# A change to a kernel

A Trainium2 kernel in Tile. Each change is traced through the code before it is run; then its result is given, and at the end why.

## The reference

~~~python
import math
import jax, jax.numpy as jnp
from jax import lax
import numpy as np
D_MODEL = 1024
BATCH = 1
SEQ = 1024
DEPTH = 1
CHUNK = 64
MIX_W = D_MODEL
FOX_W = MIX_W // 2
LRU_W = MIX_W - FOX_W
FOX_HEADS = 8
FOX_HD = FOX_W // FOX_HEADS
LRU_BLOCKS = 8
LRU_BW = LRU_W // LRU_BLOCKS
LRU_C = 8.0
CONV_K = 4
D_FF = 4 * D_MODEL
Q_BLOCK = 128
LN_EPS = 1e-5
DN_ALPHA = (2.0 * DEPTH) ** 0.25
DN_BETA = (8.0 * DEPTH) ** -0.25
Q_OFF = 0
K_OFF = Q_OFF + FOX_W
V_OFF = K_OFF + FOX_W
LX_OFF = V_OFF + FOX_W
LG_OFF = LX_OFF + LRU_W
FG_OFF = LG_OFF + LRU_W
IN_COLS = FG_OFF + FOX_HEADS
kernel_name = "fox_rglru_macaron_deepnorm_block"
def layer_norm(x, g, b):
    xf = x.astype(jnp.float32)
    mu = jnp.mean(xf, axis=-1, keepdims=True)
    var = jnp.mean(jnp.square(xf - mu), axis=-1, keepdims=True)
    y = (xf - mu) * lax.rsqrt(var + LN_EPS) * g.astype(jnp.float32) + b.astype(jnp.float32)
    return y.astype(x.dtype)
def swiglu(x, w_gate, w_up, w_down):
    return (jax.nn.silu(x @ w_gate) * (x @ w_up)) @ w_down
def forgetting_attention(q, k, v, fg_logit):
    seq = q.shape[1]
    scale = 1.0 / math.sqrt(FOX_HD)
    cum = jnp.cumsum(jax.nn.log_sigmoid(fg_logit.astype(jnp.float32)), axis=1)
    cum = cum.transpose(0, 2, 1)
    qh = q.transpose(0, 2, 1, 3)
    kh = k.transpose(0, 2, 1, 3)
    vh = v.transpose(0, 2, 1, 3)
    outs = []
    for i in range(seq // Q_BLOCK):
        q0, q1 = i * Q_BLOCK, (i + 1) * Q_BLOCK
        s = jnp.einsum('bhqd,bhkd->bhqk', qh[:, :, q0:q1], kh[:, :, :q1],
                       preferred_element_type=jnp.float32) * scale
        s = s + cum[:, :, q0:q1, None] - cum[:, :, None, :q1]
        mask = jnp.arange(q0, q1)[:, None] >= jnp.arange(q1)[None, :]
        s = jnp.where(mask, s, -1e30)
        p = jax.nn.softmax(s, axis=-1).astype(vh.dtype)
        outs.append(jnp.einsum('bhqk,bhkd->bqhd', p, vh[:, :, :q1]))
    return jnp.concatenate(outs, axis=1)
def causal_depthwise_conv(u, w, b):
    y = lax.conv_general_dilated(u, w[:, None, :], window_strides=(1,), padding=[(CONV_K - 1, 0)],
                                 dimension_numbers=('NWC', 'WIO', 'NWC'),
                                 feature_group_count=u.shape[-1])
    return y + b
def _lin_rec_combine(c1, c2):
    a1, b1 = c1
    a2, b2 = c2
    return a1 * a2, a2 * b1 + b2
def rg_lru(u, wa, ba, wx, bx, lam):
    bsz, seq, width = u.shape
    ub = u.reshape(bsz, seq, LRU_BLOCKS, LRU_BW)
    r = jax.nn.sigmoid(jnp.einsum('bshi,hij->bshj', ub, wa) + ba).reshape(bsz, seq, width)
    gi = jax.nn.sigmoid(jnp.einsum('bshi,hij->bshj', ub, wx) + bx).reshape(bsz, seq, width)
    log_a = -LRU_C * r.astype(jnp.float32) * jax.nn.softplus(-lam.astype(jnp.float32))
    a = jnp.exp(log_a)
    bterm = jnp.sqrt(-jnp.expm1(2.0 * log_a)) * (gi * u).astype(jnp.float32)
    _, h = lax.associative_scan(_lin_rec_combine, (a, bterm), axis=1)
    return h.astype(u.dtype)
def setup_inputs(seed: int = 0) -> dict:
    key = jax.random.key(seed)
    ks = iter(jax.random.split(key, 32))
    f32 = jnp.float32
    def nrm(shape, scale):
        return jax.random.normal(next(ks), shape, f32) * scale
    d_in, d_ff = D_MODEL ** -0.5, D_FF ** -0.5
    x = jax.random.normal(next(ks), (BATCH, SEQ, D_MODEL), f32)
    w_in = nrm((DEPTH, D_MODEL, IN_COLS), d_in)
    w_in = w_in.at[:, :, V_OFF:V_OFF + FOX_W].multiply(DN_BETA)
    a0 = jax.random.uniform(next(ks), (DEPTH, LRU_W), f32, 0.9, 0.999)
    p = a0 ** (1.0 / LRU_C)
    lru_lambda = jnp.log(p) - jnp.log1p(-p)
    return {
        "x": x,
        "ffn1_w_gate": nrm((DEPTH, D_MODEL, D_FF), d_in),
        "ffn1_w_up": nrm((DEPTH, D_MODEL, D_FF), d_in),
        "ffn1_w_down": nrm((DEPTH, D_FF, D_MODEL), d_ff * DN_BETA),
        "ln1_g": 1.0 + nrm((DEPTH, D_MODEL), 0.02),
        "ln1_b": nrm((DEPTH, D_MODEL), 0.02),
        "w_in": w_in,
        "b_forget": 3.0 + nrm((DEPTH, FOX_HEADS), 0.1),
        "conv_w": nrm((DEPTH, CONV_K, LRU_W), CONV_K ** -0.5),
        "conv_b": nrm((DEPTH, LRU_W), 0.02),
        "rg_wa": nrm((DEPTH, LRU_BLOCKS, LRU_BW, LRU_BW), LRU_BW ** -0.5),
        "rg_ba": nrm((DEPTH, LRU_BLOCKS, LRU_BW), 0.02),
        "rg_wx": nrm((DEPTH, LRU_BLOCKS, LRU_BW, LRU_BW), LRU_BW ** -0.5),
        "rg_bx": nrm((DEPTH, LRU_BLOCKS, LRU_BW), 0.02),
        "lru_lambda": lru_lambda,
        "w_out": nrm((DEPTH, MIX_W, D_MODEL), (MIX_W ** -0.5) * DN_BETA),
        "ln2_g": 1.0 + nrm((DEPTH, D_MODEL), 0.02),
        "ln2_b": nrm((DEPTH, D_MODEL), 0.02),
        "ffn2_w_gate": nrm((DEPTH, D_MODEL, D_FF), d_in),
        "ffn2_w_up": nrm((DEPTH, D_MODEL, D_FF), d_in),
        "ffn2_w_down": nrm((DEPTH, D_FF, D_MODEL), d_ff * DN_BETA),
        "ln3_g": 1.0 + nrm((DEPTH, D_MODEL), 0.02),
        "ln3_b": nrm((DEPTH, D_MODEL), 0.02),
    }
def reference(x, ffn1_w_gate, ffn1_w_up, ffn1_w_down, ln1_g, ln1_b, w_in, b_forget,
              conv_w, conv_b, rg_wa, rg_ba, rg_wx, rg_bx, lru_lambda, w_out,
              ln2_g, ln2_b, ffn2_w_gate, ffn2_w_up, ffn2_w_down, ln3_g, ln3_b):
    bsz, seq, _ = x.shape
    for l in range(DEPTH):
        x = layer_norm(DN_ALPHA * x + 0.5 * swiglu(x, ffn1_w_gate[l], ffn1_w_up[l], ffn1_w_down[l]),
                       ln1_g[l], ln1_b[l])
        z = x @ w_in[l]
        q = z[..., Q_OFF:Q_OFF + FOX_W].reshape(bsz, seq, FOX_HEADS, FOX_HD)
        k = z[..., K_OFF:K_OFF + FOX_W].reshape(bsz, seq, FOX_HEADS, FOX_HD)
        v = z[..., V_OFF:V_OFF + FOX_W].reshape(bsz, seq, FOX_HEADS, FOX_HD)
        fg = z[..., FG_OFF:FG_OFF + FOX_HEADS] + b_forget[l]
        fox = forgetting_attention(q, k, v, fg).reshape(bsz, seq, FOX_W)
        u = causal_depthwise_conv(z[..., LX_OFF:LX_OFF + LRU_W], conv_w[l], conv_b[l])
        rec = rg_lru(u, rg_wa[l], rg_ba[l], rg_wx[l], rg_bx[l], lru_lambda[l])
        lru = jax.nn.gelu(z[..., LG_OFF:LG_OFF + LRU_W]) * rec
        mix = jnp.concatenate([fox, lru], axis=-1) @ w_out[l]
        x = layer_norm(DN_ALPHA * x + mix, ln2_g[l], ln2_b[l])
        x = layer_norm(DN_ALPHA * x + 0.5 * swiglu(x, ffn2_w_gate[l], ffn2_w_up[l], ffn2_w_down[l]),
                       ln3_g[l], ln3_b[l])
    return x
_drawn_inputs = setup_inputs
def setup_inputs(seed=0):
    import zlib
    import numpy as np
    out = dict(_drawn_inputs(seed))
    spreads = {}
    factors = {'ln1_g': 2.671,
     'b_forget': 64.0,
     'rg_ba': 30.05,
     'rg_bx': 28.697,
     'ln2_g': 2.831,
     'ln2_b': 2.847,
     'ln3_g': 7.538,
     'ln3_b': 7.769}
    for name, (base, spread) in spreads.items():
        noise = np.random.default_rng([zlib.crc32(name.encode()), seed]).standard_normal(out[name].shape)
        drawn = base * np.exp(spread * noise) if base else spread * noise
        out[name] = __import__('jax').numpy.asarray(drawn.astype(out[name].dtype))
    for name, factor in factors.items():
        out[name] = (out[name] * factor).astype(out[name].dtype)
    return out
~~~

## The kernel

This version passes the check below. Parts that the changes do not touch are left out, as marked.

~~~python
import math
from contextlib import ExitStack, contextmanager
import concourse.bass as bass
import concourse.tile as tile
from concourse import mybir
from concourse._compat import with_exitstack
from concourse.masks import make_identity
F32 = mybir.dt.float32
F32R = mybir.dt.float32r
I32 = mybir.dt.int32
AF = mybir.ActivationFunctionType
ALU = mybir.AluOpType
PSUM = bass.MemoryType.PSUM
DRAM = bass.MemoryType.DRAM
P = 128
D = 1024
T = 1024
FF = 4096
KT = D // P
NT = T // P
H = 512
FOX = 512
HEADS = 8
Q_OFF, K_OFF, V_OFF, LX_OFF, LG_OFF, FG_OFF = 0, 512, 1024, 1536, 2048, 2560
ALPHA = 2.0 ** 0.25
EPS = 1e-5
VW = 256 + 2 * HEADS
PRODUCTS = {
# ... lines 29 to 36 left out
GELU_C = math.sqrt(2.0 / math.pi)
def f32(ap):
    return ap.bitcast(F32)
class Block:
    def __init__(self, ctx, tc):
# ... lines 42 to 44 left out
        def pool(name, bufs=1, **kw):
            return ctx.enter_context(tc.tile_pool(name=name, bufs=bufs, **kw))
# ... lines 47 to 52 left out
        self.ident = self.const.tile([P, P], F32, name="ident")
        make_identity(nc, self.ident)
        self.eps = self.const.tile([P, 1], F32, name="eps")
        nc.vector.memset(self.eps, EPS)
    @contextmanager
    def pool(self, name, bufs=1, **kw):
        with self.tc.tile_pool(name=self.nm(name), bufs=bufs, reuse_waits="tile", **kw) as p:
            yield p
    @contextmanager
    def banks(self):
        with self.pool("bank", 8, space=PSUM) as ps:
            yield lambda: ps.tile([P, H], F32, tag="b", name=self.nm("b"))
    def fetch(self, dst, src):
        if self.fetched is None:
            self.fetched = self.nc.sync.dma_start(dst, src)
        else:
            with self.tc.issue_after(self.fetched.ins):
                self.fetched = self.nc.sync.dma_start(dst, src)
    def row(self):
        return self.rowp.tile([P, D], F32, tag="row", name=self.nm("row"))
    def rows(self):
        r = {i: self.row() for i in (4, 5, 6, 7, 0, 1, 2, 3)}
        return [r[i] for i in range(NT)]
    def open_acc(self, src, half):
        if half == 0:
            self.acc = self.rows()
        for i in range(4 * half, 4 * half + 4):
            self.fetch(self.acc[i], src[i * P:(i + 1) * P, :])
            self.scale_acc(i)
    def scale_acc(self, i):
        self.nc.gpsimd.tensor_scalar(self.acc[i], self.acc[i], ALPHA, 1.0, op0=ALU.mult, op1=ALU.mult)
    @contextmanager
    def psum(self):
        with self.pool("psS", 2, space=PSUM) as self.psS, self.pool("psA", 4, space=PSUM) as self.psA:
            yield
    def nm(self, s):
        self.n += 1
        return f"{s}_{self.n}"
    def s_tile(self):
        return self.psS.tile([P, 2, H], F32, tag="s", name=self.nm("s"))
    def s_banks(self):
        s = self.s_tile()
        return iter([s[:, 0, :], s[:, 1, :]]).__next__
    def a_tile(self):
        return self.psA.tile([P, H], F32, tag="a", name=self.nm("a"))
    def raw(self, shape):
        return self.rawp.tile(shape, F32, tag="raw", name=self.nm("raw"))
    def split(self, src, shape, pool, tag):
        nc = self.nc
        hi = pool.tile(shape, F32R, tag=tag, name=self.nm("hi"))
        lo = pool.tile(shape, F32R, tag=tag, name=self.nm("lo"))
        nc.scalar.copy(hi, src)
        nc.vector.tensor_tensor(lo, src, f32(hi), ALU.subtract)
        return hi, lo
    def split_ws(self, src, k):
        hi, lo = (self.wsp.tile([P, 4 * VW], F32R, tag="ws", name=self.nm("w"))[:, 0:D].rearrange("p (k c) -> p k c", k=k) for _ in range(2))
        self.nc.scalar.copy(hi, src)
        self.nc.vector.tensor_tensor(lo, src, f32(hi), ALU.subtract)
        return hi, lo
    def mm3(self, out, lhs, rhs, first, last):
        mm = self.nc.tensor.matmul
        (ah, al), (bh, bl) = lhs, rhs
        mm(out, ah, bh, start=first, stop=False)
        mm(out, ah, bl, start=False, stop=False)
        mm(out, al, bh, start=False, stop=last)
    def open_xT(self, pool, half):
        self.xT[half] = [[pool.tile([P, 4, H], F32R, tag=f"w{2 * n + l}", name=self.nm("xT")) for l in range(2)] for n in range(2)]
    def x_parts(self, half, k):
        return tuple(t[:, k % 4, :] for t in self.xT[half][k // 4])
    def to_xT(self, i, in_s):
        nc = self.nc
        cols = slice((i % 4) * P, (i % 4 + 1) * P)
        bank = self.s_banks() if in_s else self.a_tile
        for half in range(2):
            xh, xl = (t[:, :, cols] for t in self.xT[i // 4][half])
            pt = self.transposed(self.acc[i], half, bank)
            nc.scalar.copy(xh, pt)
            self.mark = nc.vector.tensor_tensor(xl, pt, f32(xh), ALU.subtract)
        self.scale_acc(i)
    def load_gb(self, g, b, gb):
        for j, v in enumerate((g, b)):
            self.fetch(gb[:, j, :], bass.AP(tensor=v.tensor, offset=v.offset, ap=[[0, P], [1, D]]))
        self.nc.gpsimd.tensor_scalar(gb[:, 0, :], gb[:, 0, :], -1.0, 1.0, op0=ALU.mult, op1=ALU.mult)
        return gb
    def layer_norm(self, i, gb):
        nc, v = self.nc, self.nc.vector
        a = self.acc[i]
        st = self.small.tile([P, 2, 6], F32, tag="st", name=self.nm("st"))
        for j in range(2):
            v.bn_stats(st[:, j, :], a[:, j * H:(j + 1) * H])
        s = self.small.tile([P, 8], F32, tag="ln", name=self.nm("ln"))
        mv, sd, y, w = s[:, 0:2], s[:, 2:3], s[:, 3:4], s[:, 4:5]
        v.bn_aggr(mv, st)
        v.scalar_tensor_tensor(a, a, mv[:, 0:1], gb[:, 0, :], op0=ALU.subtract, op1=ALU.mult)
        nc.scalar.activation(sd, mv[:, 1:2], AF.Sqrt, bias=self.eps)
        v.tensor_scalar(w, mv[:, 1:2], EPS, 0.5, op0=ALU.add, op1=ALU.mult)
        v.reciprocal(y, sd)
        v.scalar_tensor_tensor(w, y, w, y, op0=ALU.mult, op1=ALU.mult)
        v.scalar_tensor_tensor(y, w, 1.5, y, op0=ALU.subtract, op1=ALU.mult)
        if i < NT - 1:
            nc.scalar.activation(a, a, AF.Copy, scale=y)
            nc.gpsimd.tensor_tensor(a, a, gb[:, 1, :], ALU.add)
        else:
            v.scalar_tensor_tensor(a, a, y, gb[:, 1, :], op0=ALU.mult, op1=ALU.add)
    def project(self, out, w, half, wsl=slice(0, P)):
        for k in range(KT):
            self.mm3(out, (w[0][:, k, wsl], w[1][:, k, wsl]), self.x_parts(half, k), k == 0, k == KT - 1)
    def down_tile(self, i, f_tiles, scale, halves=(0, 1)):
        ts = slice(i * P, (i + 1) * P)
        for d in halves:
            ds = slice(d * H, (d + 1) * H)
            pa = self.a_tile()
            for n, (h, w) in enumerate(f_tiles):
                self.mm3(pa, tuple(v[:, ts] for v in h), tuple(v[:, ds] for v in w), n == 0, n == len(f_tiles) - 1)
            self.nc.vector.scalar_tensor_tensor(self.acc[i][:, ds], pa, scale, self.acc[i][:, ds], op0=ALU.mult, op1=ALU.add)
    def down(self, f_tiles, scale, gb=None, after=None):
        for i in range(NT):
            self.down_tile(i, f_tiles, scale)
            if gb is not None:
                self.layer_norm(i, gb)
                if 2 <= i < 6:
                    after(i - 2)
        if gb is not None:
            for i in range(4, NT):
                after(i)
    def open_blocks(self, pool, names):
        for n in names:
            t = tuple(pool.tile([P, KT if n == "1" else 4, H], F32R, name=self.nm("A" + n)) for _ in range(2))
            if n == "1":
                self.A["11"] = tuple(v[:, 0:4, :] for v in t)
                self.A["12"] = tuple(v[:, 4:KT, :] for v in t)
            else:
                self.A[n] = t
    def transposed(self, rows, half, bank):
        pt = bank()
        for k in range(4):
            c = (4 * half + k) * P
            self.nc.tensor.transpose(pt[:, k * P:(k + 1) * P], rows[:, c:c + P], self.ident)
        return pt.rearrange("p (k t) -> p k t", t=P)
    def block_parts(self, name, j, src, eng=None):
        hi, lo = (t[:, :, j * P:(j + 1) * P] for t in self.A[name])
        self.nc.scalar.copy(hi, src)
        (eng or self.nc.vector).tensor_tensor(lo, src, f32(hi), ALU.subtract)
    def blocks_1(self, j, rows, bank):
        for half, name in enumerate(("11", "12")):
            self.block_parts(name, j, self.transposed(rows, half, bank))
    def blocks_2(self, rows, bank, tmp):
        nc, v = self.nc, self.nc.vector
        r1, r2 = rows[0:4], rows[4:NT]
        t21, s = [], []
        for j in range(4):
            t21.append(tmp())
            s.append(tmp())
            nc.scalar.copy(t21[j], self.transposed(r2[j], 0, bank))
            a22 = self.transposed(r2[j], 1, bank)
# ... lines 208 to 220 left out
    def gate_up(self, wg, wu, h_d, rows, bank, tp, wsp, aside=None):
        nc, v = self.nc, self.nc.vector
        A = self.A
        views = [w.rearrange("(k p) f -> p k f", p=P) for w in (wg, wu)]
        def block(dt=F32):
            return wsp.tile([P, 4, P], dt, tag="ws", name=self.nm("ws"))
        def weights(pair, n, w):
# ... lines 228 to 230 left out
            b21, b22 = r[:, 4:KT, 0:P], r[:, 4:KT, P:]
            def parts(src):
                hi, lo = block(F32R), block(F32R)
                nc.scalar.copy(hi, src)
                v.tensor_tensor(lo, src, f32(hi), ALU.subtract)
                return hi, lo
            def less(x, y):
                t = tp.tile([P, 4, P], F32, tag="t", name=self.nm("t"))
                v.tensor_tensor(t, x, y, ALU.subtract)
                return t
# ... lines 241 to 262 left out
        def halves(n):
            t = [self.row() for _ in range((n + 1) // 2)]
            return [t[k // 2][:, k % 2 * H:(k % 2 + 1) * H] for k in range(n)]
        class Matrix:
            def __init__(m):
                m.w = {}
                m.p1, m.p5 = halves(2)
            def product(m, n, a):
                x = bank()
                for k in range(4):
                    self.mm3(x, tuple(t[:, k, :] for t in m.w[n]), tuple(t[:, k, :] for t in A[a]), k == 0, k == 3)
                return x
            def one(m):
                nc.scalar.copy(m.p1, m.product("11", "11"))
            def two(m):
                v.tensor_tensor(m.c[0], m.product("21", "12"), m.p1, ALU.add)
            def five(m):
                nc.scalar.copy(m.p5, m.product("t1", "s1"))
            def six(m):
                v.tensor_tensor(m.u, m.product("t2", "s2"), m.p1, ALU.add)
                v.tensor_tensor(m.c[1], m.u, m.p5, ALU.add)
            def three(m):
                v.tensor_tensor(m.c[1], m.product("22", "s4"), m.c[1], ALU.add)
            def seven(m):
                v.tensor_tensor(m.u, m.product("t3", "s3"), m.u, ALU.add)
                v.tensor_tensor(m.c[3], m.u, m.p5, ALU.add)
            def four(m):
                v.tensor_tensor(m.c[2], m.product("t4", "22"), m.u, ALU.add)
            def four_alone(m):
                nc.scalar.copy(m.c[2], m.product("t4", "22"))
            def seven_four(m):
                m.seven()
                v.tensor_tensor(m.c[2], m.c[2], m.u, ALU.add)
        def silu(g):
            for t in g:
                nc.scalar.activation(t, t, AF.Silu)
        for pair in range(FF // P // 2):
# ... lines 300 to 332 left out
            else:
                for x in w:
                    list(x)
                for m in (gate, up):
                    for step in ("one", "two", "five", "six", "three", "seven", "four"):
                        getattr(m, step)()
                    if m is gate:
                        silu(gate.c)
            def finish(pair=pair, gate=gate, up=up, h=h, u=u, s5=s5):
                for x, y in zip(up.c, gate.c):
                    v.tensor_tensor(x, x, y, ALU.mult)
                a11, a12, a21, a22 = up.c
                v.tensor_tensor(s5, a11, a12, ALU.add)
                v.tensor_tensor(u[:, 0:H], a11, a22, ALU.add)
                v.tensor_tensor(u[:, H:], a21, a22, ALU.add)
                v.tensor_tensor(a21, a21, a11, ALU.subtract)
                v.tensor_tensor(a12, a12, a22, ALU.subtract)
                d = h_d[pair // 4][:, pair % 4].rearrange("r p t -> p r t")
                for n, t in enumerate((*h, u)):
                    nc.gpsimd.dma_start(d[:, 2 * n:2 * n + 2], t.rearrange("p (r t) -> p r t", r=2))
                return nc.gpsimd.dma_start(d[:, 6], s5)
# ... lines 354 to 359 left out
    def down_ffn(self, wd, h_d, ln, order, vp, wp, finish, src, hooks, tail, after=None):
        nc, v = self.nc, self.nc.vector
        NQ, last = FF // P // 8, len(order) - 1
        wd_v = wd.rearrange("(q two p) d -> two p q d", two=2, p=P)
        with self.pool("dn_gb") as gp, self.pool("dn_b") as bp, self.pool("dn_t", 3) as tp:
# ... lines 365 to 367 left out
            def load(slot):
                if slot >= NQ * len(order):
                    return
                n, q = divmod(slot, NQ)
                idx, (b, c, _), _ = PRODUCTS[order[n]]
                for name in (b, c):
                    if name and (name, q) not in blocks:
                        t = blocks[name, q] = homes[name].tile([P, 4, H], F32, tag=f"w{q}", name=self.nm("wd"))
                        j = int(name[1]) - 1
                        self.fetch(t, wd_v[int(name[0]) - 1][:, 4 * q:4 * q + 4, j * H:(j + 1) * H])
                raws[slot] = self.raw([P, 4, H])
                self.fetch(raws[slot], h_d[q][idx].rearrange("f p t -> p f t"))
            def parts(src):
                t = self.wsp.tile([P, 4 * VW], F32R, tag="ws", name=self.nm("ws"))
                hi, lo = t[:, 0:H], t[:, H:2 * H]
                nc.scalar.copy(hi, src)
                self.mark = v.tensor_tensor(lo, src, f32(hi), ALU.subtract)
                return hi, lo
            def operands(n, f):
                q, j = divmod(f, 4)
                b, c, op = PRODUCTS[order[n]][1]
                x = parts(raws[NQ * n + q][:, j, :])
                y = blocks[b, q][:, j, :]
                if c:
                    t = tp.tile([P, H], F32, tag="t", name=self.nm("t"))
                    (nc.gpsimd if n == last else v).tensor_tensor(t, y, blocks[c, q][:, j, :], op)
                    y = t
                return x, parts(y)
            def product(n, f, t, x, y):
                self.mm3(banks[n][t], tuple(p[:, t * P:(t + 1) * P] for p in x), y, f == 0, f == 4 * NQ - 1)
            def add(n, t, m, j, sign):
                a = self.acc[4 * m + t][:, j * H:(j + 1) * H]
                v.scalar_tensor_tensor(a, banks[n][t], 0.5 * sign, a, op0=ALU.mult, op1=ALU.add)
            def adds(n, t):
                return [lambda c=c: add(n, t, *c) for c in PRODUCTS[order[n]][2]]
            def norm(i):
                self.layer_norm(i, self.gb)
            def rest():
                with self.tc.issue_after(self.mark.ins):
                    finish()
            def open_gb():
                self.gb = self.load_gb(*ln, gp.tile([P, 2, D], F32, name=self.nm("gb")))
            tasks = {(0, 2): [rest], (0, 8): [lambda: self.open_acc(src, 0)], (3, 8): [open_gb]}
            tasks[1, 8] = [lambda: self.open_acc(src, 1)]
            for n in range(last):
                for t in range(4):
                    tasks[n + 1, 2 + t] = adds(n, t)
            for (n, f), g in hooks(norm).items():
                tasks.setdefault((n, f), []).extend(g)
            for slot in range(2):
                load(slot)
            for n in range(len(order)):
                if n % 2 == 0:
                    banks[n] = [self.a_tile() for _ in range(4)]
# ... lines 422 to 425 left out
                for f in range(4 * NQ):
                    held.append((f, *operands(n, f)))
                    if n < last or f < 4 * NQ - tail:
                        for t in range(4):
                            product(n, f, t, *held[-1][1:])
                        held = []
                    for g in tasks.get((n, f), []):
                        g()
                    if f % 4 == 3:
                        load(NQ * n + f // 4 + 2)
            for t in range(4):
                for f, x, y in held:
                    product(last, f, t, x, y)
                for g in adds(last, t):
                    g()
# ... lines 441 to 443 left out
    def log1p_exp_neg_abs(self, pool, x, shape):
        nc = self.nc
        e, z, z2, s = (pool.tile(shape, F32, name=self.nm("lp")) for _ in range(4))
        nc.scalar.activation(e, x, AF.Abs)
        nc.scalar.activation(e, e, AF.Exp, scale=-1.0)
# ... lines 449 to 458 left out
    def mixer_consts(self, conv_w, conv_b, wa, ba, wx, bx, lam, b_forget, w_in):
        nc, c = self.nc, self.const
        self.cw = c.tile([P, 4, 4], F32, name="cw")
# ... lines 462 to 464 left out
        for nme, v in (("cb", conv_b), ("hba", ba.rearrange("b j -> (b j)")), ("hbx", bx.rearrange("b j -> (b j)")), ("lam", lam)):
            t = c.tile([P, 4], F32, name=nme)
# ... lines 467 to 471 left out
        self.sp2 = c.tile([P, 4], F32, name="sp2")
        self.spm4 = c.tile([P, 4], F32, name="spm4")
# ... lines 474 to 479 left out
        self.gate_raw = c.tile([P, 2, P], F32, name="gate_raw")
        nc.gpsimd.memset(self.gate_raw, 0.0)
        self.bf = c.tile([P, HEADS], F32, name="bf")
        nc.gpsimd.dma_start(self.bf, bass.AP(tensor=b_forget.tensor, offset=b_forget.offset, ap=[[0, P], [1, HEADS]]))
        wr = c.tile([P, KT, HEADS], F32, name="wfr")
        nc.gpsimd.dma_start(wr, w_in.rearrange("(k p) f -> p k f", p=P)[:, :, FG_OFF:FG_OFF + HEADS])
        self.fgz = c.tile([P, HEADS, NT], F32, name="fgz")
        self.wf = wr
        self.tri = c.tile([P, P], F32, name="tri")
        self.ones = c.tile([P, P], F32, name="ones")
        nc.gpsimd.memset(self.ones, 1.0)
        nc.gpsimd.affine_select(self.tri, self.ones, pattern=[[1, P]], compare_op=ALU.is_ge, fill=0.0, base=0, channel_multiplier=-1)
    def gate_w(self, c, tp):
        raw = self.gate_raw
        for n, src in enumerate(self.gate_src):
            for b in range(2):
                self.nc.gpsimd.dma_start(raw[b * 64:(b + 1) * 64, n, b * 64:(b + 1) * 64], src[b, c])
        return self.split(raw, [P, 2, P], tp, "gw")
    def lru(self, c, half, s, tp, mix, state, between):
        nc, v = self.nc, self.nc.vector
        def tmp(tag, shape=(P, H), dt=F32):
            return tp.tile(list(shape), dt, tag=tag, name=self.nm(tag))
        zx = tp.tile([P, H + 3], F32, tag="zx", name=self.nm("zx"))
# ... lines 503 to 507 left out
        if half == 0:
            state["z"] = self.small.tile([P, 3], F32, tag="zc", name=self.nm("zc"))
# ... lines 510 to 514 left out
        nc.scalar.activation(g, g, AF.Tanh, scale=GELU_C)
# ... lines 516 to 543 left out
        if half == 0:
            state["h"] = self.small.tile([P, 1], F32, tag="hc", name=self.nm("hc"))
# ... lines 546 to 550 left out
    def forget(self):
# ... lines 552 to 566 left out
        ct = c.tile([n, P], F32, name="ct")
        v.tensor_copy(ct, pt[0:n, 0:P])
        self.cum_d = self.dram.tile([HEADS, T], F32, name="cum_d")
        nc.sync.dma_start(self.cum_d.rearrange("h (i t) -> (h i) t", t=P), ct)
    def columns(self, w_in, *offs):
        r = self.raw([P, 2, KT, P])
        for n, off in enumerate(offs):
            self.nc.sync.dma_start(r[:, n], w_in.rearrange("(k p) f -> p k f", p=P)[:, :, off:off + P])
        return [self.split_ws(r[:, n], KT) for n in range(2)]
    def mixer_in(self, w_in, lw, qw, later):
        nc = self.nc
        wv = w_in.rearrange("(k p) f -> p k f", p=P)
        self.q_d, self.k_d = (self.dram.tile([HEADS, 2, 64, T], F32, name=f"{n}_d") for n in "qk")
        self.v_d = self.dram.tile([HEADS, T, P], F32, name="v_d")
        self.mix_lru = []
        with self.tc.tile_pool(name="lru_t", bufs=1, reuse_waits="tile") as tp, \
                self.tc.tile_pool(name="lru_g", bufs=4, reuse_waits="tile") as gp, \
                self.tc.tile_pool(name="ev", bufs=3, reuse_waits="tile") as ev:
            def lru_half(c, half):
                s = self.s_tile()
                self.project(s[:, 0, :], lw[0], half)
                self.project(s[:, 1, :], lw[1], half)
                for g in later[:2]:
                    g()
                self.lru(c, half, s, tp, mix, state, lambda: qk_half(c, half))
            def qk_half(c, half):
# ... lines 593 to 599 left out
                for n, (scale, dst) in enumerate(zip((-0.125, 1.0), (self.q_d, self.k_d))):
                    hl = [ev.tile([P, H], F32R, tag="ev", name=self.nm("ev")) for _ in range(2)]
# ... lines 602 to 605 left out
            def v_tile(i):
# ... lines 607 to 619 left out
                hl = ev.tile([P, 4, 2, 64], F32R, tag="ev", name=self.nm("evv"))
# ... lines 621 to 627 left out
            for c in range(4):
                mix = tuple(self.hp.tile([P, T], F32R, tag="h", name=self.nm("mix")) for _ in range(2))
# ... lines 630 to 642 left out
                cc = c // 2
                r = self.raw([P, KT, 2 * P])
                nc.sync.dma_start(r, wv[:, :, V_OFF + cc * 256:V_OFF + (cc + 1) * 256])
                vw = []
                for g in range(2):
                    ks = slice(4 * g, 4 * g + 4)
                    hi, lo = (self.wsp.tile([P, 4, VW], F32R, tag="ws", name=self.nm("wv")) for _ in range(2))
                    nc.scalar.copy(hi[:, :, 0:256], r[:, ks, :])
                    nc.vector.tensor_tensor(lo[:, :, 0:256], r[:, ks, :], f32(hi[:, :, 0:256]), ALU.subtract)
                    if cc == 0:
                        f = hi[:, :, 256:VW]
                        nc.scalar.copy(f[:, :, 0:HEADS], self.wf[:, ks, :])
                        nc.vector.tensor_tensor(f[:, :, HEADS:], self.wf[:, ks, :], f32(f[:, :, 0:HEADS]), ALU.subtract)
                    vw.append((hi, lo))
                for i in range(NT):
                    v_tile(i)
                if cc == 0:
                    self.forget()
    def out_w(self, w_out, row0):
        w = []
        wv = w_out.rearrange("(f p) d -> p f d", p=P)
        for c in range(2):
            r = self.raw([P, 2, D])
            f0 = row0 // P + 2 * c
            self.nc.sync.dma_start(r, wv[:, f0:f0 + 2, :])
            for j in range(2):
                w.append(tuple(t[:, 0, :] for t in self.split_ws(r[:, j:j + 1, :], 1)))
        return w
    def attention(self, w_out, mixp):
        nc, v = self.nc, self.nc.vector
        mm = nc.tensor.matmul
        self.mix_fox = []
        lru_tiles = list(zip(self.mix_lru, self.out_w(w_out, FOX)))
        with self.pool("att_p", 3) as pp, self.pool("att_t", 1) as tp, self.pool("att_pt", 6) as ptp, self.pool("att_qk", 2) as qkp:
            def load(h):
                cum = qkp.tile([P, T], F32, tag="cum", name=self.nm("cum"))
                q, kh, kl = (qkp.tile([P, T], F32R, tag=t, name=self.nm(t)) for t in ("q", "kh", "kl"))
                vt = qkp.tile([P, NT, P], F32R, tag="v", name=self.nm("v"))
                nc.sync.dma_start(f32(q), self.q_d[h].rearrange("l d t -> (l d) t"))
                for j in range(2):
                    rows = slice(64 * j, 64 * j + 64)
                    nc.sync.dma_start(f32(kh[rows]), self.k_d[h, 0])
                    nc.sync.dma_start(f32(kl[rows]), self.k_d[h, 1])
                nc.sync.dma_start(f32(vt), self.v_d[h].rearrange("(j p) d -> p j d", p=P))
                row = self.cum_d[h:h + 1, :]
                nc.sync.dma_start(cum, bass.AP(tensor=row.tensor, offset=row.offset, ap=[[0, P], [1, T]]))
                return q, kh, kl, vt, cum
            def probs(h, i):
# ... lines 691 to 693 left out
                s = self.s_tile()
                for bank in range((n + H - 1) // H):
                    c1 = min(max(n - bank * H, 256), H)
                    cols = slice(bank * H, bank * H + c1)
                    mm(s[:, bank, 0:c1], q[:, ts], kh[:, cols], start=True, stop=False)
                    mm(s[:, bank, 0:c1], q[:, ts], kl[:, cols], start=False, stop=True)
                sf = s.rearrange("p b c -> p (b c)")
                p = pp.tile([P, T], F32, tag="p", name=self.nm("p"))
                nc.gpsimd.affine_select(cum[:, ts], cum[:, ts], pattern=[[-1, P]], compare_op=ALU.is_ge, fill=1e30, base=0, channel_multiplier=1)
                m = self.small.tile([P, 4], F32, tag="m", name=self.nm("m"))
                v.tensor_tensor_reduce(p[:, 0:n], sf[:, 0:n], cum[:, 0:n], 1.0, 3e38, ALU.add, ALU.min, m[:, 1:2])
# ... lines 705 to 708 left out
            def to_pT(h, i, p):
                if i % 2:
                    pts[h, i // 2] = [tuple(ptp.tile([P, 4, 256], F32R, tag="pt", name=self.nm("pt")) for _ in range(2))
                                      for _ in range((i + 4) // 4)]
                for g in range((i + 4) // 4):
                    js = range(4 * g, min(4 * g + 4, i + 1))
                    pa = self.a_tile()
                    for j in js:
                        nc.tensor.transpose(pa[:, (j % 4) * P:(j % 4 + 1) * P], p[:, j * P:(j + 1) * P], self.ident)
                    w = len(js)
                    pav = pa.rearrange("p (j t) -> p j t", j=4)[:, 0:w, :]
                    hi, lo = (x[:, 0:w, (i % 2) * P:(i % 2 + 1) * P] for x in pts[h, i // 2][g])
                    nc.scalar.copy(hi, pav)
                    v.tensor_tensor(lo, pav, f32(hi), ALU.subtract)
            def values(h, qt):
                vt = heads[h][3]
                b = h % 2
                rows, rest = slice(64 * b, 64 * b + 64), slice(64 - 64 * b, P - 64 * b)
                pv = self.a_tile()
                last = 2 * qt + 1
                for j in range(last + 1):
                    ps = slice(P, 256) if j == last else slice(0, 256)
                    for l in range(2):
                        mm(pv[:, ps], vt[:, j, :], pts[h, qt][j // 4][l][:, j % 4, ps], start=j == 0 and l == 0, stop=j == last and l == 1)
                cols = slice(qt * 256, (qt + 1) * 256)
                t = outs[h // 2]
                nc.scalar.copy(t[rows, cols], pv[rest, 0:256])
                v.tensor_tensor(t[rows, cols], t[rows, cols], pv[rows, 0:256], ALU.add)
                if b:
                    hi, lo = (x[:, cols] for x in mixes[h // 2])
                    nc.scalar.copy(hi, t[:, cols])
                    v.tensor_tensor(lo, t[:, cols], f32(hi), ALU.subtract)
                    if qt == 0 and h < HEADS - 1:
                        for l in range(2):
                            nc.gpsimd.dma_start(mix_d[h // 2][l], f32(mixes[h // 2][l]))
            heads, pts, ps, outs, mixes = {}, {}, {}, {}, {}
            mix_d = [self.dram.tile([2, P, T], F32, name=f"mix{c}_d") for c in range(3)]
            units = [(h, i) for h in range(HEADS) for i in reversed(range(NT))]
            fill = [(i, d) for i in range(NT) for d in range(2)]
            AHEAD = 3
            heads[0] = load(0)
            for n in range(len(units) + AHEAD + 1):
                if n < len(units):
                    h, i = units[n]
                    if i == 5 and h + 1 < HEADS:
                        heads[h + 1] = load(h + 1)
                    if i == NT - 1:
                        if h % 2 == 0:
                            outs[h // 2] = tp.tile([P, T], F32, tag="o", name=self.nm("o"))
                        else:
                            mixes[h // 2] = tuple(mixp.tile([P, T], F32R, tag="h", name=self.nm("mix")) for _ in range(2))
                    ps[n] = probs(h, i)
                if 0 <= n - AHEAD < len(units):
                    to_pT(*units[n - AHEAD], ps.pop(n - AHEAD))
                if 0 <= n - AHEAD - 1 < len(units):
                    h, i = units[n - AHEAD - 1]
                    if i % 2 == 0:
                        values(h, i // 2)
                if fill and (n < 4 or n % 4 == 0):
                    i, d = fill.pop(0)
                    self.down_tile(i, lru_tiles, 1.0, (d,))
            for c in range(3):
                self.mix_fox.append(tuple(self.hp.tile([P, T], F32R, tag="h", name=self.nm("mix")) for _ in range(2)))
                for l in range(2):
                    nc.sync.dma_start(f32(self.mix_fox[c][l]), mix_d[c][l])
            self.mix_fox.append(mixes[3])
@with_exitstack
def kernel_body(
    ctx: ExitStack,
    tc: tile.TileContext,
    x, ffn1_w_gate, ffn1_w_up, ffn1_w_down, ln1_g, ln1_b, w_in, b_forget, conv_w, conv_b,
    rg_wa, rg_ba, rg_wx, rg_bx, lru_lambda, w_out, ln2_g, ln2_b,
    ffn2_w_gate, ffn2_w_up, ffn2_w_down, ln3_g, ln3_b,
    out,
):
    nc = tc.nc
    blk = Block(ctx, tc)
    xf = x[0]
    h_d = [[blk.dram.tile([7, 4, P, H], F32, name=f"h{n}{q}_d") for q in range(4)] for n in range(2)]
    x2_d = blk.dram.tile([T, D], F32, name="x2_d")
    REST = ("s1", "s2", "s4", "s3")
    with blk.pool("xl", side="right") as xl, blk.pool("x1") as x1, blk.pool("gu_t", 4) as tp, blk.pool("x22") as x22, \
            blk.pool("gu_ws", 16) as wsp, blk.banks() as bank:
        blk.open_blocks(x1, ("1",))
        blk.open_blocks(x22, ("22",))
        blk.open_blocks(xl, REST[::-1])
        rows = blk.rows()
        for i in range(NT):
            if i < 4:
                nc.sync.dma_start(rows[i], xf[i * P:(i + 1) * P, :])
            else:
                nc.gpsimd.dma_start(rows[i], xf[i * P:(i + 1) * P, :])
        for j in range(4):
            blk.blocks_1(j, rows[j], bank)
        finish = blk.gate_up(ffn1_w_gate[0], ffn1_w_up[0], h_d[0], rows, bank, tp, wsp, lambda: blk.mixer_consts(
            conv_w[0], conv_b[0], rg_wa[0], rg_ba[0], rg_wx[0], rg_bx[0], lru_lambda[0], b_forget[0], w_in[0]))
    with blk.psum():
        left = ExitStack()
        blk.wsp = left.enter_context(blk.pool("mx_ws", 8))
        with blk.pool("dn_v", side="right") as vp, blk.pool("dn_w", side="right") as wp:
            first = []
            def hooks(norm):
                def xT(i, in_s):
                    return lambda: blk.to_xT(i, in_s)
                def lru_columns():
                    first.append(blk.columns(w_in[0], LX_OFF, LG_OFF))
                n = [lambda i=i: norm(i) for i in range(4)]
                return {
                    (6, 0): [lambda: blk.open_xT(vp, 0)], (6, 4): [n[0]], (6, 6): [n[1]], (6, 7): [xT(0, True)], (6, 8): [n[2]],
                    (6, 9): [xT(1, True)], (6, 10): [n[3]], (6, 11): [xT(2, True)], (6, 12): [xT(3, True)], (6, 13): [lru_columns],
                }
            blk.down_ffn(ffn1_w_down[0], h_d[0], (ln1_g[0], ln1_b[0]), (5, 2, 1, 4, 7, 3, 6), vp, wp, finish, xf, hooks, 0)
            blk.open_xT(wp, 1)
            first.append(blk.columns(w_in[0], Q_OFF, K_OFF))
            blk.hp = left.enter_context(blk.pool("mx", 8))
            blk.mixer_in(w_in[0], *first, [lambda i=i: blk.to_xT(i, False) for i in range(4, NT)])
        mp = left.enter_context(blk.pool("mxp", 2))
        blk.attention(w_out[0], mp)
        right = ExitStack()
        xr = right.enter_context(blk.pool("xr", side="right"))
        wsp = right.enter_context(blk.pool("gu_ws", 16, side="right"))
        blk.open_blocks(xr, ("22", "1"))
        w_fox = blk.out_w(w_out[0], 0)
        gb = blk.load_gb(ln2_g[0], ln2_b[0], blk.raw([P, 2, D]))
        def normed(i):
            nc.gpsimd.dma_start(x2_d[i * P:(i + 1) * P, :], blk.acc[i])
            if i < 4:
                blk.blocks_1(i, blk.acc[i], blk.s_banks())
        blk.down(list(zip(blk.mix_fox, w_fox)), 1.0, gb, normed)
        left.close()
    with blk.pool("xl") as xl, blk.pool("gu_t", 4) as tp, blk.banks() as bank:
        blk.open_blocks(xl, REST)
        finish = blk.gate_up(ffn2_w_gate[0], ffn2_w_up[0], h_d[1], blk.acc, bank, tp, wsp)
    right.close()
    with blk.psum(), blk.pool("dn_ws", 10) as blk.wsp, blk.pool("dn_v", side="right") as vp, blk.pool("dn_w", side="right") as wp:
        def store(i):
            nc.sync.dma_start(out[0, i * P:(i + 1) * P, :], blk.acc[i])
        def hooks(norm):
            n = [lambda i=i: (norm(i), store(i)) for i in range(4)]
            return {(6, 5): [n[0]], (6, 7): [n[1]], (6, 9): [n[2]], (6, 11): [n[3]]}
        blk.down_ffn(ffn2_w_down[0], h_d[1], (ln3_g[0], ln3_b[0]), (5, 2, 1, 4, 7, 3, 6), vp, wp, finish, x2_d, hooks, 5, store)
_INS = ['x', 'ffn1_w_gate', 'ffn1_w_up', 'ffn1_w_down', 'ln1_g', 'ln1_b', 'w_in', 'b_forget', 'conv_w', 'conv_b',
        'rg_wa', 'rg_ba', 'rg_wx', 'rg_bx', 'lru_lambda', 'w_out', 'ln2_g', 'ln2_b',
        'ffn2_w_gate', 'ffn2_w_up', 'ffn2_w_down', 'ln3_g', 'ln3_b']
_OUTS = [((1, T, D), 'float32')]
def kernel(**inputs):
# ... lines 855 to 861 left out
    for name in _INS:
        a = _np.ascontiguousarray(inputs[name])
        arrays[f"in_{name}_dram"] = a
        args.append(nc.dram_tensor(f"in_{name}_dram", a.shape, _mybir.dt.from_np(a.dtype), kind="ExternalInput").ap())
    for i, (shape, dtype) in enumerate(_OUTS):
        dt = _mybir.dt.from_np(_np.dtype(dtype))
        args.append(nc.dram_tensor(f"out_{i}_dram", shape, dt, kind="ExternalOutput").ap())
# ... lines 869 to 873 left out
~~~

## The check

Each version is built for the chip and then run in the instruction-level simulator with its race detector on. The run must end, and the outputs must be finite and agree with the reference within bounds. A version can fail by a data race, a semaphore race, a deadlock, NaN or inf, wrong values, a read of memory that it has not written, or a refusal by the build. The simulator fills memory that was never written with NaN and refuses most reads of bytes that still belong to an earlier tile. Tile gives a tile its slot at its first write; tiles of one tag take their slots in the order in which the code first writes them, while other ready work may be reordered; a deadlock over slots is found when the kernel is built.

## Change 1, to the kernel above

~~~diff
--- before.py
+++ after.py
@@ -130,12 +130,12 @@
             self.mark = nc.vector.tensor_tensor(xl, pt, f32(xh), ALU.subtract)
         self.scale_acc(i)
     def load_gb(self, g, b, gb):
-        for j, v in enumerate((g, b)):
-            self.fetch(gb[:, j, :], bass.AP(tensor=v.tensor, offset=v.offset, ap=[[0, P], [1, D]]))
-        self.nc.gpsimd.tensor_scalar(gb[:, 0, :], gb[:, 0, :], -1.0, 1.0, op0=ALU.mult, op1=ALU.mult)
-        return gb
-    def layer_norm(self, i, gb):
-        nc, v = self.nc, self.nc.vector
+        for t, v in zip(gb, (g, b)):
+            self.fetch(t, bass.AP(tensor=v.tensor, offset=v.offset, ap=[[0, P], [1, D]]))
+        self.nc.gpsimd.tensor_scalar(gb[0], gb[0], -1.0, 1.0, op0=ALU.mult, op1=ALU.mult)
+        self.gb = gb
+    def layer_norm(self, i, last=NT - 1):
+        nc, v, gb = self.nc, self.nc.vector, self.gb
         a = self.acc[i]
         st = self.small.tile([P, 2, 6], F32, tag="st", name=self.nm("st"))
         for j in range(2):
@@ -143,17 +143,17 @@
         s = self.small.tile([P, 8], F32, tag="ln", name=self.nm("ln"))
         mv, sd, y, w = s[:, 0:2], s[:, 2:3], s[:, 3:4], s[:, 4:5]
         v.bn_aggr(mv, st)
-        v.scalar_tensor_tensor(a, a, mv[:, 0:1], gb[:, 0, :], op0=ALU.subtract, op1=ALU.mult)
+        v.scalar_tensor_tensor(a, a, mv[:, 0:1], gb[0], op0=ALU.subtract, op1=ALU.mult)
         nc.scalar.activation(sd, mv[:, 1:2], AF.Sqrt, bias=self.eps)
         v.tensor_scalar(w, mv[:, 1:2], EPS, 0.5, op0=ALU.add, op1=ALU.mult)
         v.reciprocal(y, sd)
         v.scalar_tensor_tensor(w, y, w, y, op0=ALU.mult, op1=ALU.mult)
         v.scalar_tensor_tensor(y, w, 1.5, y, op0=ALU.subtract, op1=ALU.mult)
-        if i < NT - 1:
+        if i != last:
             nc.scalar.activation(a, a, AF.Copy, scale=y)
-            nc.gpsimd.tensor_tensor(a, a, gb[:, 1, :], ALU.add)
+            nc.gpsimd.tensor_tensor(a, a, gb[1], ALU.add)
         else:
-            v.scalar_tensor_tensor(a, a, y, gb[:, 1, :], op0=ALU.mult, op1=ALU.add)
+            v.scalar_tensor_tensor(a, a, y, gb[1], op0=ALU.mult, op1=ALU.add)
     def project(self, out, w, half, wsl=slice(0, P)):
         for k in range(KT):
             self.mm3(out, (w[0][:, k, wsl], w[1][:, k, wsl]), self.x_parts(half, k), k == 0, k == KT - 1)
@@ -165,16 +165,6 @@
             for n, (h, w) in enumerate(f_tiles):
                 self.mm3(pa, tuple(v[:, ts] for v in h), tuple(v[:, ds] for v in w), n == 0, n == len(f_tiles) - 1)
             self.nc.vector.scalar_tensor_tensor(self.acc[i][:, ds], pa, scale, self.acc[i][:, ds], op0=ALU.mult, op1=ALU.add)
-    def down(self, f_tiles, scale, gb=None, after=None):
-        for i in range(NT):
-            self.down_tile(i, f_tiles, scale)
-            if gb is not None:
-                self.layer_norm(i, gb)
-                if 2 <= i < 6:
-                    after(i - 2)
-        if gb is not None:
-            for i in range(4, NT):
-                after(i)
     def open_blocks(self, pool, names):
         for n in names:
             t = tuple(pool.tile([P, KT if n == "1" else 4, H], F32R, name=self.nm("A" + n)) for _ in range(2))
@@ -401,13 +391,13 @@
             def adds(n, t):
                 return [lambda c=c: add(n, t, *c) for c in PRODUCTS[order[n]][2]]
             def norm(i):
-                self.layer_norm(i, self.gb)
+                self.layer_norm(i)
             def rest():
                 with self.tc.issue_after(self.mark.ins):
                     finish()
             def open_gb():
-                self.gb = self.load_gb(*ln, gp.tile([P, 2, D], F32, name=self.nm("gb")))
-            tasks = {(0, 2): [rest], (0, 8): [lambda: self.open_acc(src, 0)], (3, 8): [open_gb]}
+                self.load_gb(*ln, [gp.tile([P, D], F32, name=self.nm("gb")) for _ in range(2)])
+            tasks = {(0, 2): [rest], (0, 12): [lambda: self.open_acc(src, 0)], (3, 8): [open_gb]}
             tasks[1, 8] = [lambda: self.open_acc(src, 1)]
             for n in range(last):
                 for t in range(4):
@@ -668,10 +658,9 @@
             for j in range(2):
                 w.append(tuple(t[:, 0, :] for t in self.split_ws(r[:, j:j + 1, :], 1)))
         return w
-    def attention(self, w_out, mixp):
+    def attention(self, w_out, mixp, ln, normed):
         nc, v = self.nc, self.nc.vector
         mm = nc.tensor.matmul
-        self.mix_fox = []
         lru_tiles = list(zip(self.mix_lru, self.out_w(w_out, FOX)))
         with self.pool("att_p", 3) as pp, self.pool("att_t", 1) as tp, self.pool("att_pt", 6) as ptp, self.pool("att_qk", 2) as qkp:
             def load(h):
@@ -743,14 +732,17 @@
                             nc.gpsimd.dma_start(mix_d[h // 2][l], f32(mixes[h // 2][l]))
             heads, pts, ps, outs, mixes = {}, {}, {}, {}, {}
             mix_d = [self.dram.tile([2, P, T], F32, name=f"mix{c}_d") for c in range(3)]
-            units = [(h, i) for h in range(HEADS) for i in reversed(range(NT))]
+            units = [(h, i) for h in range(HEADS - 2) for i in reversed(range(NT))]
+            units += [(6 + h, i) for h, i in ((0, 7), (0, 6), (0, 5), (0, 4), (1, 7), (1, 6), (0, 3), (0, 2),
+                                              (1, 5), (1, 4), (0, 1), (0, 0), (1, 3), (1, 2), (1, 1), (1, 0))]
+            tiles = []
             fill = [(i, d) for i in range(NT) for d in range(2)]
             AHEAD = 3
             heads[0] = load(0)
-            for n in range(len(units) + AHEAD + 1):
+            for n in range(len(units) + AHEAD + 4):
                 if n < len(units):
                     h, i = units[n]
-                    if i == 5 and h + 1 < HEADS:
+                    if i == 5 and h < 6 or (h, i) == (6, 6):
                         heads[h + 1] = load(h + 1)
                     if i == NT - 1:
                         if h % 2 == 0:
@@ -764,14 +756,24 @@
                     h, i = units[n - AHEAD - 1]
                     if i % 2 == 0:
                         values(h, i // 2)
-                if fill and (n < 4 or n % 4 == 0):
+                        if h == HEADS - 1:
+                            tiles += [i + 1, i]
+                if fill and (n < 6 or n % 4 == 0):
                     i, d = fill.pop(0)
                     self.down_tile(i, lru_tiles, 1.0, (d,))
-            for c in range(3):
-                self.mix_fox.append(tuple(self.hp.tile([P, T], F32R, tag="h", name=self.nm("mix")) for _ in range(2)))
-                for l in range(2):
-                    nc.sync.dma_start(f32(self.mix_fox[c][l]), mix_d[c][l])
-            self.mix_fox.append(mixes[3])
+                if n == 48:
+                    mix = []
+                    for c in range(3):
+                        mix.append(tuple(self.hp.tile([P, T], F32R, tag="h", name=self.nm("mix")) for _ in range(2)))
+                        for l in range(2):
+                            nc.sync.dma_start(f32(mix[c][l]), mix_d[c][l])
+                    self.load_gb(*ln, [self.hp.tile([P, T], F32, tag="h", name=self.nm("gb")) for _ in range(2)])
+                    w_fox = self.out_w(w_out, 0)
+                elif tiles and n > 56:
+                    i = tiles.pop(0)
+                    self.down_tile(i, list(zip(mix + [mixes[3]], w_fox)), 1.0)
+                    self.layer_norm(i, 0)
+                    normed(i)
 @with_exitstack
 def kernel_body(
     ctx: ExitStack,
@@ -823,26 +825,25 @@
             blk.hp = left.enter_context(blk.pool("mx", 8))
             blk.mixer_in(w_in[0], *first, [lambda i=i: blk.to_xT(i, False) for i in range(4, NT)])
         mp = left.enter_context(blk.pool("mxp", 2))
-        blk.attention(w_out[0], mp)
+        blk.fetched = None
+        blk.attention(w_out[0], mp, (ln2_g[0], ln2_b[0]),
+                      lambda i: nc.gpsimd.dma_start(x2_d[(i + 4) % NT * P:((i + 4) % NT + 1) * P, :], blk.acc[i]))
+        rows = blk.acc[4:] + blk.acc[:4]
         right = ExitStack()
         xr = right.enter_context(blk.pool("xr", side="right"))
         wsp = right.enter_context(blk.pool("gu_ws", 16, side="right"))
         blk.open_blocks(xr, ("22", "1"))
-        w_fox = blk.out_w(w_out[0], 0)
-        gb = blk.load_gb(ln2_g[0], ln2_b[0], blk.raw([P, 2, D]))
-        def normed(i):
-            nc.gpsimd.dma_start(x2_d[i * P:(i + 1) * P, :], blk.acc[i])
-            if i < 4:
-                blk.blocks_1(i, blk.acc[i], blk.s_banks())
-        blk.down(list(zip(blk.mix_fox, w_fox)), 1.0, gb, normed)
+        for j in range(4):
+            blk.blocks_1(j, rows[j], blk.s_banks())
         left.close()
     with blk.pool("xl") as xl, blk.pool("gu_t", 4) as tp, blk.banks() as bank:
         blk.open_blocks(xl, REST)
-        finish = blk.gate_up(ffn2_w_gate[0], ffn2_w_up[0], h_d[1], blk.acc, bank, tp, wsp)
+        finish = blk.gate_up(ffn2_w_gate[0], ffn2_w_up[0], h_d[1], rows, bank, tp, wsp)
     right.close()
     with blk.psum(), blk.pool("dn_ws", 10) as blk.wsp, blk.pool("dn_v", side="right") as vp, blk.pool("dn_w", side="right") as wp:
         def store(i):
-            nc.sync.dma_start(out[0, i * P:(i + 1) * P, :], blk.acc[i])
+            t = (i + 4) % NT
+            nc.sync.dma_start(out[0, t * P:(t + 1) * P, :], blk.acc[i])
         def hooks(norm):
             n = [lambda i=i: (norm(i), store(i)) for i in range(4)]
             return {(6, 5): [n[0]], (6, 7): [n[1]], (6, 9): [n[2]], (6, 11): [n[3]]}
~~~

### Trace

1. The hunks in order.
- `load_gb` takes two separate tiles, `gb[0]` and `gb[1]`, and stores them in `self.gb`. `layer_norm(i, last=NT - 1)` reads `self.gb`.
- `down` is removed, and with it the loop that ran the fox product, the norm and `after`.
- In `down_ffn`, gb becomes two `[P, D]` tiles in pool `dn_gb`, and `open_acc(src, 0)` moves from (0, 8) to (0, 12).
- `attention` gets `ln` and `normed`. Heads 6 and 7 are interleaved in `units`, `load` of head 7 moves to (6, 6), and the loop runs `len(units) + AHEAD + 4` trips.
- `fill` pops at `n < 6`. At `n == 48` come the reads of `mix_d`, the gb tiles (tag "h") and `w_fox` (tag "ws"). At `n > 56` come the fox `down_tile`, `layer_norm(i, 0)` and `normed`.
- `kernel_body` resets `fetched`, writes `x2_d` with tiles rotated by 4, uses `rows = blk.acc[4:] + blk.acc[:4]`, and rotates `store`.

2. Do the gb tiles in `dn_gb` (bufs 1) share one slot? They carry distinct names from `self.nm("gb")` and no tag. `open_blocks` also makes two simultaneously live, untagged tiles in a bufs=1 pool from one expression, and both must stay live for `mm3`, so differently named tiles hold separate slots. Bytes are the same: 2 × 4 KiB against 8 KiB. Operands of the norm are `[P, D]` SBUF tiles on Vector and GpSimd, as legal as the slices were.

3. `layer_norm(i, 0)`: `i != last` sends tiles 7 to 1 through Scalar and GpSimd, and tile 0 through Vector. Both branches compute `a*y + b`. In `down_ffn`, `norm` keeps last = 7. Lines 441 to 443 are left out, so their call is not judged.

4. The move to (0, 12): the first `adds` are at (1, 2) and later, after (0, 12) in code, so `acc` exists before it is added to. `self.acc = self.rows()` still precedes them. The slots released by `finish` at (0, 2) come earlier. This closes on `tasks[n + 1, 2 + t] = adds(n, t)`.

5. Rotation. Tile i goes to `x2_d` position (i+4)%8, so position j holds token tile (j+4)%8. `rows[j]` is `acc[(j+4)%8]`, the same tile, so `h_d` columns and `open_acc(x2_d)` agree. `store(i)` writes position i to token tile (i+4)%8. For i = 0 that is tile 4, and for i = 7 tile 3. Consistent. How `blocks_2` allocates its temporaries from `tmp` is partly left out.

6. Unit order. Indices 0 to 47 are heads 0 to 5, eight each. Then 48: (6,7), 49: (6,6), 50: (6,5), 51: (6,4), 52: (7,7), 53: (7,6), 54: (6,3), 55: (6,2), 56: (7,5), 57: (7,4), 58: (6,1), 59: (6,0), 60 to 63: (7,3) to (7,0). Within each head i still descends, which the in-place `affine_select` on `cum[:, ts]` needs, because the diagonal columns are overwritten only after the larger i have read them.

7. Is head 7 loaded before use and can it get slots? `att_qk` has 2 slots per tag. `load(7)` is at n = 49 and `probs(7, 7)` at n = 52. The `v` slot of head 5 is freed by `values(5, 0)` at n = 47 + 4 = 51. That step waits on nothing of head 7, and its PE instructions come before `probs(7, 7)`. The earlier pattern is the same shape, load at 8h+2 against release at 8h+3. No cycle appears here.

8. `att_pt` has 6 slots. Pair (h, 7) needs 4 tiles and pair (h, 5) needs 4. At the new sequence (6,5) then (7,7), group 0 takes the two free slots and group 1 waits for `values(6, 2)`, which needs one `a` bank. Two `pa` and one `pv` fit in the four banks of `psA`. Closes on `self.pool("psA", 4, ...)`.

9. Slots of `mx` (8, tag "h"). `mix_lru` holds 8 tiles, read by `fill`. Pops: n = 0 to 5 gives 6, and n = 8, 12, ..., 44 gives 10, total 16. The last reader is therefore in code at n = 44, before n = 48. New demand is 6 mix tiles plus 2 gb = 8, so it fits. `mx_ws`: 8 tiles for the lru weights, 8 for `w_fox`, freed by the same readers. This closes.

10. Are the bytes in `mix_d` written before the new reads? The reader at n == 48 is `nc.sync.dma_start(f32(mix[c][l]), mix_d[c][l])` for c = 0, 1, 2. The only writer is `nc.gpsimd.dma_start(mix_d[h // 2][l], f32(mixes[h // 2][l]))` under `if b`, `qt == 0 and h < HEADS - 1`.
- c = 0: h = 1, i = 0, unit 15, `values` at n = 15 + AHEAD + 1 = 19. Before 48.
- c = 1: h = 3, unit 31, n = 35. Before 48.
- c = 2: h = 5, unit 8·5 + 7 = 47, n = 51. After 48.
At n = 48 the `values` step serves unit 44 = (5, 3), which is odd, so nothing is called. `values(5, 1)` comes at n = 49 and `values(5, 0)` at n = 51.

11. Could Tile order that read behind the later write? Dependencies follow the code's order of accesses, so a read traced at n = 48 makes the write at n = 51 a write-after-read, and the write is held behind the read rather than the reverse. `mix_d[2]` is a DRAM tile of its own (`name=f"mix{c}_d"`), so no earlier write fills it. Both parts, l = 0 and l = 1, are read unwritten. Before the change the reads stood after the whole loop, past n = 51, so this is new and holds on every schedule.

12. What follows the read: the unwritten bytes would enter `mix[2]`, then `down_tile` from n = 57 on, into every row of `acc`. The read itself is met first.

13. Remaining places. `tiles` gains 7, 6 at n = 57 (unit 53), 5, 4 at 61, 3, 2 at 65, 1, 0 at 67. One pop each trip finishes at n = 68, within the last trip 70. Each uses `mixes[3]` columns written by `values(7, ·)` earlier in code. `outs[3]` is first written at `values(6, 3)`, n = 53, after `outs[2]` is last read at 51. `mixes[3]` is first written at n = 57, after the DMAs of `mixes[2]`. `blocks_1` for `rows[0:4]` = tiles 4 to 7 follows all norms.

14. Weighing: the slots, rotation and interleaving hold on the printed lines. The one certain fault is the load of `mix_d[2]` three trips before its only writes. The forecast is a read of never-written memory. A less likely form of the same fault is NaN reported downstream.

Verdict before the run: it reads memory that it has not written, or goes out of bounds (chance of passing: 4 in 100).

### Result

The version produced NaN or inf.

~~~text
NonfiniteError: mix2_d_9851 has 131072 nan elements, 100%
~~~

## Trying a fix

Step 10 found this fault: `mix2_d` is `mix_d[2]`, and 131072 elements are one `[P, T]` half, 128 × 1024, wholly NaN because it is read unwritten. The suffix 9851 is likely generated. The reads must follow `values(5, 0)` at n = 51 and precede the first `down_tile` at 57.

~~~diff
--- before.py
+++ after.py
@@ -762,5 +762,5 @@
                     i, d = fill.pop(0)
                     self.down_tile(i, lru_tiles, 1.0, (d,))
-                if n == 48:
+                if n == 52:
                     mix = []
                     for c in range(3):
~~~

At n = 52 every `mix_d` write precedes its read in the code, so each read waits for written bytes. The last `fill` pop at 44 still frees the 8 "h" and 8 "ws" tiles. `load(7)` now precedes the reads in the code and waits only for head 5, finished at 51. The first consumer comes at 57. Remaining doubt: wrong values in the rotated order, which the NaN may have hidden, and the left-out lines. Chance of passing: 88 in 100.

The patched version passed the check.

The patched version passed in the simulator; it was not run on a chip. The patch cures the fault: the reads of `mix_d[2]` now wait for its writes of n = 51. "the first `down_tile` at 57" should be the first fox `down_tile`: `fill` calls `down_tile` from n = 0. The block moves four trips later and stays inside the loop. By the code's order `n == 51` would also put the reads behind the writes, because `values` stands before the block in the trip (not run).

## Why change 1 failed

Tile takes dependencies from the code's order of accesses, so a read written ahead of the only write to its bytes never gets them: the write is held behind the read. The message names the tensor. In the original kernel the reads stood after the whole loop, behind every write.

A chip would be harmed: the DMA would load whatever the DRAM held and the sums would take it in (not run).

The trace in hindsight. The trace's cause was right, but the run reported it as NaN, where the verdict expected a report of a read of unwritten memory or of an access out of bounds. Step 10 decided it, with n = 19, 35 and 51 against 48; recounted, they hold. Step 11 rightly gave the order of read and write. Step 12 holds: "The read itself is met first"; the run reported the NaN values in `mix2_d`, the source of that read, and not in a tile further on. Step 14 expects NaN only as a less likely report "downstream"; NaN was the report, but at the DRAM tile itself.

The patched version, which differs only in `n == 52`, passed, so the doubts on slots, rotation and interleaving are settled for it in the simulator. Steps 3 and 5 touched left-out lines and said so. Step 14 names no second certain fault.

To carry over. When a read is moved from after a software-pipelined loop into it, compute the trip on which the last write to its bytes is issued, pipeline delay included, and check that the read comes later in the code, be it in the same trip.
